# A change to a kernel

A Trainium2 kernel in raw Bass. Each change is traced through the code before it is run; then its result is given, and at the end why.

## The inputs

From the reference program:

~~~python
D_MODEL = 1024
BATCH = 1
SEQ = 256
DEPTH = 2
N_META = 16
HEAD_DIM = 64
N_Q_HEADS = 8
N_KV_HEADS = 2
GROUP = N_Q_HEADS // N_KV_HEADS
ATTN_WIDTH = N_Q_HEADS * HEAD_DIM
KV_WIDTH = N_KV_HEADS * HEAD_DIM
WINDOW = 128
BLOCK = 128
CONV_CH = D_MODEL // 2
CONV_WIDTH = 31
N_BUCKETS = 32
MAX_DISTANCE = 128
D_FF = 2816
N_EXPERTS = 8
TOP_K = 2
D_EXPERT = 1408
N_DENSE = (DEPTH + 1) // 2
N_MOE = DEPTH // 2
ALPHA = (2 * DEPTH) ** 0.25
BETA = (8 * DEPTH) ** -0.25
LN_EPS = 1e-5
Q_END = ATTN_WIDTH
K_END = Q_END + KV_WIDTH
V_END = K_END + KV_WIDTH
GLU_END = V_END + 2 * CONV_CH
GA_END = GLU_END + D_MODEL
GC_END = GA_END + D_MODEL
IN_WIDTH = GC_END
GRID_W = 64
CTX_LEN = 256
N_MIXERS = 2
N_HEADS = 16
HEAD_DIM_2 = D_MODEL // N_HEADS
NA_KH = 8
NA_KW = 16
NA_QCB = NA_KW
NA_KCB = 2 * NA_KW
WA_KV_HEADS = 4
WA_GROUPS = N_HEADS // WA_KV_HEADS
WA_WINDOW = 128
WA_BLOCK = 128
FFN_RES = 0.5
ROPE_BASE = 10000.0
N_MOD = 9
ALPHA_2 = (2 * DEPTH) ** 0.25
NEG_INF = -1e30
def setup_inputs(seed=0):
    out = dict(first_inputs(seed))
    for name, value in second_inputs(seed + 1).items():
        if name != "x":
            out[name + "_2"] = value
    return out
def setup_inputs(seed=0):
    import zlib
    import numpy as np
    out = dict(_drawn_inputs(seed))
    spreads = {}
    factors = {'conv_b': 4.659,
     'conv_ln_g': 14.112,
     'conv_ln_b': 26.286,
     'sinks': 23.664,
     'ctx_2': 121.39,
     'b_mod_2': 7.934,
     'na_rpb_2': 64.0,
     'wa_sinks_2': 143.894,
     'rel_bias': 2.817,
     'c_ctx_2': 3.21}
    for name, (base, spread) in spreads.items():
        noise = np.random.default_rng([zlib.crc32(name.encode()), seed]).standard_normal(out[name].shape)
        drawn = base * np.exp(spread * noise) if base else spread * noise
        out[name] = __import__('jax').numpy.asarray(drawn.astype(out[name].dtype))
    for name, factor in factors.items():
        out[name] = (out[name] * factor).astype(out[name].dtype)
    return out
~~~

## The kernel

This version passes the check below. Parts that the changes do not touch are left out, as marked.

~~~python
import math
from contextlib import ExitStack, nullcontext
import numpy as np
import concourse.bass as bass
import concourse.mybir as mybir
F32 = mybir.dt.float32
F32R = mybir.dt.float32r
U32 = mybir.dt.uint32
ACT = mybir.ActivationFunctionType
ALU = mybir.AluOpType
AX_X = mybir.AxisListType.X
P = 128
D = 1024
KC = D // P
NMETA, SEQ, CTX = 16, 256, 256
L1 = NMETA + SEQ
T2 = SEQ + CTX
TALL = L1 + CTX
# ... lines 19 to 21 left out
HD = 64
SCALE = HD ** -0.5
# ... lines 24 to 28 left out
KCV = CONVC // P
# ... lines 30 to 32 left out
RAW_SLOTS = 4
# ... lines 34 to 37 left out
BANK_SETS = 4
# ... lines 39 to 41 left out
BW = 400
RPB_R, RPB_C = 15, 31
RPB_LEN = 16 * RPB_R * RPB_C
C_ID, C_PERM, C_COS, C_SIN = 0, 128, 256, 512
C_NAM, C_WAM, C_IOTA, C_END = 768, 832, 1344, 1352
# ... lines 47 to 91 left out
        self.name, self.n_iter, self.kinds, self.cols, self.n, self.last = name, n_iter, kinds, cols, len(kinds), last
# ... lines 93 to 113 left out
        per = len(range(r, self.n, RAW_SLOTS))
# ... lines 115 to 132 left out
        before = self.prev if isinstance(i, int) and i == 0 else self
# ... lines 134 to 140 left out
        after = self.n - 1 - max(x for x in range(self.n) if x % BANK_SETS == s)
# ... lines 142 to 144 left out
    ph = {}
    prev = None
    full, down = [W_STEP] * KH, [D_EXP] * KC
    def add(name, n_iter, kinds, cols=None):
# ... lines 149 to 173 left out
        self.sem, self.n, self.off = sem, 0, 0
# ... lines 175 to 181 left out
def build(nc, ins, out, upto=99):
    ph = plan()
    ctx = ExitStack()
    with ctx:
        def sb(name, shape, dt=F32, where=None):
            return (where or ctx).enter_context(nc.sbuf_tensor(name, shape, dt))
        def sem(name):
            return ctx.enter_context(nc.semaphore(name))
# ... lines 190 to 193 left out
        UH = sb("UH", [P, KC, TALL], F32R)
        UL = sb("UL", [P, KC, TALL], F32R)
# ... lines 196 to 199 left out
        CST = sb("CST", [P, C_END])
# ... lines 201 to 207 left out
        EPST = sb("EPST", [P, 1])
        SK1 = sb("SK1", [P, 2, 8])
# ... lines 210 to 220 stand in the diff
        IXF = sb("IXF", [P, 2, 8])
        OH1 = sb("OH1", [P, 2, 8])
        OH2 = sb("OH2", [P, 2, 8])
        GT = sb("GT", [P, 2, 4])
        with ExitStack() as region:
# ... lines 226 to 228 left out
            CB = sb("CB", [P, N_EXP, SEQ], where=region)
            SC4 = sb("SC4", [P, KC, 32, 4], F32R, region)
            MROW = sb("MROW", [4, 2, 256], where=region)
        SIL, HT = SILHT[:, 0:2, :], SILHT[:, 2:4, :]
        CBB = SILHT[:, :, :].rearrange("p a b -> p (a b)").rearrange("p (t e c) -> p t e c", t=2, e=N_EXP)
# ... lines 234 to 254 stand in the diff
            RB = sb("RB", [NBUCK + 1, 8], where=region)
            with ExitStack() as sub:
                Q1 = sb("Q1", [P, 6, L1], where=sub)
                B1 = [sb(f"B1_{q}", [P, 8, n], where=sub) for q, n in enumerate((NMETA, NMETA + P, L1))]
# ... lines 259 to 261 left out
        PS = [ctx.enter_context(nc.psum_tensor(f"PS{b}", [P, 512], F32)) for b in range(8)]
        bias_rows = nc.dram_tensor("bias_rows", (8, 2, P, BW), F32, kind="Internal").ap()
        rpb_rows = nc.dram_tensor("rpb_rows", (64, RPB_LEN), F32, kind="Internal").ap()
        mod_rows = nc.dram_tensor("mod_rows", (4, MOD_STEPS, 256), F32, kind="Internal").ap()
        na_bias = nc.dram_tensor("na_bias", (8, 2, 64, 2, 2, SEQ), F32, kind="Internal").ap()
        IDENT = CST[:, C_ID:C_ID + P]
# ... lines 268 to 277 left out
        s_eva = sem("s_eva")
        s_evd = sem("s_evd")
# ... lines 280 to 295 left out
        s_sc = sem("s_sc")
        s_sb = sem("s_sb")
        s_ex = sem("s_ex")
        s_tp = sem("s_tp")
        s_pt = sem("s_pt")
        s_pv = sem("s_pv")
        s_o = sem("s_o")
# ... lines 303 to 310 stand in the diff
        s_nb = sem("s_nb")
        s_rpb = sem("s_rpb")
# ... lines 313 to 337 left out
        LN_BASE, base = {}, 0
# ... lines 339 to 342 left out
        SIL_BASE, base = {}, 0
# ... lines 344 to 346 left out
        HID_BASE, base = {}, 0
        for n in ("ffn", "moe", "fa0", "fb0", "fa1", "fb1"):
            HID_BASE[n] = base
            base += KH * ph[n].n_iter
        def iterate(eng, p, body):
            if p.last:
                for i in range(p.n_iter):
                    body(i)
# ... lines 355 to 390 stand in the diff
            a.hi = a.qts[-1][0] + a.qts[-1][1]
        def bounds(p, s, h):
# ... lines 393 to 395 left out
        def multiplied(eng, p, i, s):
            eng.wait_ge(s_pc, p.piece(i, s, PIECES - 1) + 1)
        def unit_of(a, u):
            half, qt = divmod(u, len(a.qts))
# ... lines 400 to 407 stand in the diff
        def vec(col, n=1):
            return VEC[:, col:col + n]
# ... lines 410 to 414 left out
        def _(sp):
            def load(p, i, s, src):
                if not (p.prev is None and s < RAW_SLOTS):
                    sp.wait_ge(s_lo, p.raw_user(i, s))
                sp.dma_start(RAW[:, s % RAW_SLOTS, 0:p.cols[s]], src).then_inc(s_raw[s % RAW_SLOTS], 16)
# ... lines 420 to 437 left out
            def bias_tiles(layer):
# ... lines 439 to 446 left out
                for q, (q0, nq) in enumerate(((0, NMETA), (NMETA, P), (NMETA + P, P))):
                    nk = q0 + nq
                    pieces = [(0, 0, NMETA)] + ([(1, NMETA, nk - NMETA)] if q else [])
                    for v, k0, n in pieces:
                        src = bass.AP(tensor=bias_rows.tensor, offset=v * P * BW + L1 - q0 + k0,
# ... lines 452 to 469 left out
            for i in range(DEPTH):
# ... lines 471 to 479 left out
                if i == 0:
                    a = atts["na"]
                    sp.wait_ge(s_nas, 16 * 64)
                    sp.wait_ge(s_pc, ph["naqkv"].p0)
                    with sp.Fori(0, a.inner) as it:
                        sp.wait_ge(s_sb, a.unit0 + it * a.units)
# ... lines 486 to 488 left out
            sp.wait_ge(s_ln, LN_BASE["2b1"] + KC)
            sp.dma_start(out, H[:, :, NMETA:L1]).then_inc(s_out, 16)
            sp.wait_ge(s_out, 16)
        @block.gpsimd
        def _(pool):
# ... lines 494 to 498 left out
            for qr in range(4):
                for h in range(16):
                    src = bass.AP(tensor=rpb_rows.tensor,
                                  offset=h * RPB_R * RPB_C + (7 - qr) * RPB_C + 15,
# ... lines 503 to 540 stand in the diff
                pe.wait_ge(s_lo, p.piece(i, s, h) + 1)
                slot = p.piece_slot(s, h)
                order = [(g, x) for g in range(len(groups)) for x in range(len(groups[g][1]))]
                if arrives:
                    order.sort(key=lambda gx: gx[1])
                for g, x in order:
                    ps, terms, opens, closes = groups[g]
                    if arrives and g == 0:
                        pe.wait_ge(arrives[0], arrives[1][x])
                    col, mh, ml = terms[x]
# ... lines 551 to 555 left out
            def begin(p, i, s):
                if s >= BANK_SETS or p.n_iter > 1:
                    kind, count = p.bank_user(i, s)
                    pe.wait_ge(s_evd if kind == "d" else s_eva, count)
# ... lines 560 to 564 left out
            def pair_step(p, i, s, xh, xl, u=None):
                begin(p, i, s)
                for h in range(PIECES):
                    groups = []
                    for j in range(2):
                        ps = PS[2 * (s % BANK_SETS) + j][:, 0:xh(0).shape[1]]
# ... lines 571 to 611 left out
            def norm(name, src, ones, c0, n, waits):
                b0, cs = LN_BASE[name], (KCV if name.startswith("cv") else KC)
                for sm, v in waits:
                    pe.wait_ge(sm, v)
                for c in range(cs):
                    last = pe.matmul(PS[0][:, 0:n], ones[:, :], src[:, c, c0:c0 + n], start=(c == 0), stop=(c == cs - 1))
                last.then_inc(s_mean, 1)
                for c in range(cs):
                    pe.wait_ge(s_sq, b0 + c + 1)
                    last = pe.matmul(PS[1][:, 0:n], ones[:, :], TMP[:, c % 4, 0:n], start=(c == 0), stop=(c == cs - 1))
# ... lines 622 to 699 stand in the diff
            pe.matmul(PS[1][0:8, 0:BW], RB[:, :], OHT[:, BW:2 * BW], start=True, stop=True).then_inc(s_brow, 1)
            pe.wait_ge(s_brow, 4)
            norm("emb", H, ONES, 0, L1, [(s_x, 32)])
            for i in range(DEPTH):
                c0, n = (0, L1) if i == 0 else (NMETA, SEQ)
                straight(f"win{i}", 0, L1)
                pe.wait_ge(s_eva, ph[f"win{i}"].evacs("a", 0, 15))
# ... lines 707 to 710 left out
                pe.wait_ge(s_atl, atts[f"b{i}"].it0 + 4)
                pe.wait_ge(s_ul, KC * (U_IDX["win0" if i == 0 else "win1"] + 1))
                pe.wait_ge(s_mixl, (KCV + KC) * i + KCV)
                for s in range(p.n):
                    if s >= 2:
                        pe.wait_ge(s_evd, p.evacs("d", 0, s - 1))
                    for b in range(2):
                        groups = [(PS[4 * (s % 2) + 2 * m + b][:, 0:n],
# ... lines 719 to 780 left out
        def _(act):
# ... lines 782 to 802 left out
            def norm(name, src, dst, gcol, c0, n, func=ACT.Identity):
# ... lines 804 to 811 left out
                for c in range(cs):
                    act.wait_ge(s_nrm, b0 + c + 1)
                    act.activation(dst[:, c, c0:c0 + n], src[:, c, c0:c0 + n], func,
                                   bias=vec(gcol + cs + c), scale=vec(gcol + c)).then_inc(s_ln, 1)
# ... lines 816 to 830 left out
            def experts(name, n):
                p = ph[name]
                def body(i):
                    s = 0
                    for k in range(KH):
# ... lines 836 to 842 left out
                        act.wait_ge(s_evd, p.evacs("d", i, s + 1))
                        act.activation(HIDH[:, k, 0:n], HT[:, k % 2, 0:n], ACT.Copy).then_inc(s_hid, 1)
# ... lines 845 to 847 left out
                        if p.kinds[s] == "a":
# ... lines 849 to 853 left out
                            act.activation(MROW[:, k % 2, :], PS[2 * (s % BANK_SETS)][0:4, 0:256], ACT.Copy).then_inc(s_eva, 1)
                            act.wait_ge(s_eva, p.evacs("a", i, s + 1))
# ... lines 856 to 860 left out
                        s += 1
                    if "a" in p.kinds:
# ... lines 863 to 884 stand in the diff
                        col = SK1[:, a.layer, bass.ds(c, 1)] if name[0] == "b" else SK2[:, bass.ds(c, 1)]
                        last = act.activation(ESK[0:nq, b:b + 1], col[0:nq, :], ACT.Exp, bias=NM[0:nq, b:b + 1])
                    last.then_inc(s_ex, 1)
# ... lines 888 to 927 stand in the diff
            act.activation(BROW[:, 0:BW], PS[0][0:8, 0:BW], ACT.Copy).then_inc(s_brow, 1)
            act.activation(BROW[:, BW:2 * BW], PS[1][0:8, 0:BW], ACT.Copy).then_inc(s_brow, 1)
# ... lines 930 to 932 left out
            norm("emb", H, H, V_EMB, 0, L1)
            for i in range(DEPTH):
                c0, n = (0, L1) if i == 0 else (NMETA, SEQ)
# ... lines 936 to 942 stand in the diff
                    if s >= 5:
                        act.wait_ge(s_evd, p.evacs("d", 0, s - 1))
                    act.activation(TMP[:, s % 2, 0:L1], PS[2 * (s % BANK_SETS) + 1][:, 0:L1], ACT.Sigmoid).then_inc(s_sil, 1)
                    ahead(p, 0, s, (1,))
                for s in range(7, 15):
# ... lines 948 to 951 left out
                    last.then_inc(s_eva, 1)
# ... lines 953 to 955 left out
                for c in range(KCV):
                    act.wait_ge(s_ln, LN_BASE[f"cv{i}"] + c + 1)
                    act.activation(UH[:, 4 + c, c0:c0 + n], CONV[:, c, c0:c0 + n], ACT.Copy).then_inc(s_mixh, 1)
# ... lines 959 to 971 left out
                if i == 1:
# ... lines 973 to 979 left out
                    for b in range(4):
                        act.activation(CB[:, 2 * b:2 * b + 2, :].rearrange("p a t -> p (a t)"), PS[4 + b][:, :],
                                       ACT.Copy).then_inc(s_cb, 1)
# ... lines 983 to 986 left out
            for i in range(DEPTH):
# ... lines 988 to 990 left out
                experts(f"fa{i}", T2)
                norm(f"2a{i}", H, H, V_B + 48 * i, NMETA, T2)
                nm = "waqkv" if i else "naqkv"
                make_u(nm, NMETA, T2, True, None)
# ... lines 995 to 1001 stand in the diff
                    attention("na")
# ... lines 1003 to 1009 stand in the diff
                    ahead(p, 0, s)
                norm(f"2n{i}", H, H, V_B + 48 * i + 16, NMETA, nb)
# ... lines 1012 to 1016 left out
        def _(dve):
            own = Tally(s_dve)
            def link(ins):
                own.inc(ins)
                dve.wait_ge(s_dve, own.value)
            class looped:
                def __init__(self, i, n_iter, per):
                    self.i, self.n_iter, self.per = i, n_iter, per
                def __enter__(self):
                    self.n0 = own.n
                    own.off = 0 if isinstance(self.i, int) else self.i * self.per
                def __exit__(self, *a):
                    assert own.n - self.n0 == self.per, (own.n - self.n0, self.per)
                    own.off = 0
                    if not isinstance(self.i, int):
                        own.n = self.n0 + self.per * self.n_iter
            def low(p, i, s, h):
                lo, hi = bounds(p, s, h)
# ... lines 1035 to 1038 left out
            def ahead(p, i, s, pieces=range(PIECES)):
                later = p.step_ahead(i, s)
                for h in pieces if later else ():
                    low(*later, h)
            def norm(name, src, c0, n):
                b0, cs = LN_BASE[name], (KCV if name.startswith("cv") else KC)
# ... lines 1045 to 1079 left out
            def experts(name, c0, n, gate=None):
# ... lines 1081 to 1083 left out
                def body(i):
# ... lines 1085 to 1103 left out
                    for m in range(KC):
                        ahead(p, i, s, (0,))
                        multiplied(dve, p, i, s)
                        ps = PS[2 * (s % BANK_SETS)]
                        if m == 0:
                            dve.wait_ge(s_evd, p.evacs("d", i, s))
                        if moe:
# ... lines 1111 to 1113 left out
                            dve.tensor_tensor(x, x, HT[:, m % 2, 0:n], ALU.add).then_inc(s_evd, 1)
                        elif gate is None:
                            x = H[:, m, c0:c0 + n]
                            dve.tensor_tensor(x, x, ps[:, 0:n], ALU.add).then_inc(s_evd, 1)
# ... lines 1118 to 1126 left out
            def gated(ps, m, n, gate):
                for st, (t0, nt) in enumerate(STREAM):
                    if t0 < NMETA + n:
                        x = H[:, m, t0:t0 + nt]
                        last = dve.scalar_tensor_tensor(x, ps[:, t0 - NMETA:t0 - NMETA + nt], mod(*gate, m, st), x,
                                                        ALU.mult, ALU.add)
                last.then_inc(s_evd, 1)
# ... lines 1134 to 1198 stand in the diff
                        x = HPAD[:, c, c0 + w:c0 + w + n]
                        y = CONV[:, c, c0:c0 + n]
# ... lines 1201 to 1206 left out
                        else:
                            dve.wait_ge(s_dve, own.value - KCV + 1 + c)
                            dve.scalar_tensor_tensor(y, x, tap, y, ALU.mult, ALU.add).then_inc(s_cv, 1)
# ... lines 1210 to 1371 left out
    both = np.stack([g, u], 2).reshape(e, KC, P, 2, KH, P)
# ... lines 1373 to 1436 left out
def kernel(**inputs):
# ... lines 1438 to 1441 left out
    ins = {k: nc.dram_tensor(f"in_{k}", a.shape, F32, kind="ExternalInput").ap() for k, a in arrays.items()}
# ... lines 1443 to 1447 left out
~~~

## The check

Each version is built for the chip and then run in the instruction-level simulator with its race detector on. The run must end, and the outputs must be finite and agree with the reference within bounds. A version can fail by a data race, a semaphore race, a deadlock, NaN or inf, wrong values, a read of memory that it has not written, or a refusal by the build. The simulator fills memory that was never written with NaN and refuses most reads of bytes that still belong to an earlier tile. The race detector takes semaphore waits and drains, with what follows from them, as order. Queue order serves between TensorE's matmuls and transposes, except in the row-tile case below; on another engine it does not order a compute instruction's write after an earlier compute instruction's read, whatever the distance. It also counts as data races, when nothing orders them, two engines on one PSUM bank and 32-partition quadrant, reads included; two matmuls from different row tiles of one tiling mode into one bank and quadrant; and two Pool instructions in which different Q7 cores both read or both write the same 16 partitions, the cores being counted from each operand's start partition. A wait on an engine's compute instruction covers its earlier compute instructions. Most reads of SBUF or PSUM bytes last written under another tensor's name are refused, padding included.

## Change 1, to the kernel above

~~~diff
--- before.py
+++ after.py
@@ -210,11 +210,11 @@
         SK2 = sb("SK2", [P, 16])
         NSK1 = sb("NSK1", [P, 2, 8])
         NSK2 = sb("NSK2", [P, 16])
-        NM = sb("NM", [P, 2])
-        NMX = sb("NMX", [P, 2])
-        DEN = sb("DEN", [P, 2])
-        ESK = sb("ESK", [P, 2])
-        RDEN = sb("RDEN", [P, 2])
+        NM = sb("NM", [P, 4])
+        NMX = sb("NMX", [P, 4])
+        DEN = sb("DEN", [P, 4])
+        ESK = sb("ESK", [P, 4])
+        RDEN = sb("RDEN", [P, 4])
         LG = sb("LG", [P, 2, 8])
         MX8 = sb("MX8", [P, 2, 8])
         IX8 = sb("IX8", [P, 2, 8], U32)
@@ -234,21 +234,18 @@
         with ExitStack() as region:
             QKV = sb("QKV", [P, 24, T2], where=region)
             NB = sb("NB", [P, 2, 2, SEQ], where=region)
-            QS2 = sb("QS2", [P, T2], where=region)
-            KS2 = sb("KS2", [P, T2], where=region)
-            VT2 = sb("VT2", [P, T2], where=region)
-            VS2 = sb("VS2", [P, 4, P], where=region)
-            SB2 = sb("SB2", [P, 2, T2], where=region)
+            QS2 = sb("QS2", [P, 2, T2], where=region)
+            SB2 = sb("SB2", [P, 4, T2], where=region)
             PT2 = sb("PT2", [P, 2, T2], where=region)
             OS2 = sb("OS2", [P, 4, P], where=region)
         with ExitStack() as region:
             SG = sb("SG", [P, 16, L1], where=region)
             HPAD = sb("HPAD", [P, KCV, TAPS - 1 + L1], where=region)
             CONV = sb("CONV", [P, KCV, L1], where=region)
-            QS1 = sb("QS1", [P, L1], where=region)
-            VS1 = sb("VS1", [P, 3, P], where=region)
-            SB1 = sb("SB1", [P, 2, T2], where=region)
-            PT1 = sb("PT1", [P, 2, T2], where=region)
+            QS1 = sb("QS1", [P, 2, L1], where=region)
+            VS1 = sb("VS1", [P, 3 * P], where=region)
+            SB1 = sb("SB1", [P, 4, L1], where=region)
+            PT1 = sb("PT1", [P, 2, 3 * P], where=region)
             OS1 = sb("OS1", [P, 3, P], where=region)
             OHT = sb("OHT", [NBUCK + 1, 2 * BW], where=region)
             BROW = sb("BROW", [8, 2 * BW], where=region)
@@ -303,8 +300,8 @@
         s_ot = sem("s_ot")
         s_ath = sem("s_ath")
         s_atl = sem("s_atl")
+        s_zero = sem("s_zero")
         s_stq = sem("s_stq")
-        s_stk = sem("s_stk")
         s_vt = sem("s_vt")
         s_vs = sem("s_vs")
         s_nbd = sem("s_nbd")
@@ -355,36 +352,48 @@
             else:
                 with eng.Fori(0, p.n_iter) as i:
                     body(i)
-        def pairs_of_heads(eng, a):
+        def pairs_of_heads(eng, a, count):
             if a.name == "b0":
-                return [nullcontext(i) for i in range(a.inner)]
-            return [eng.Fori(0, a.inner)]
+                return [nullcontext(i) for i in range(count)]
+            return [eng.Fori(0, count)]
         class Att:
             pass
         atts = {}
         unit = kvn = its = 0
-        for name, nq, groups, inner, kv_dyn in (
-                ("b0", 3, 1, 4, False), ("b1", 2, 1, 4, False), ("na", 4, 1, 8, True), ("wa", 2, 2, 4, False)):
+        for name, nq, groups, inner, values in (
+                ("b0", 3, 1, 4, 1), ("b1", 2, 1, 4, 1), ("na", 4, 1, 8, 8), ("wa", 2, 2, 4, 2)):
             a = atts[name] = Att()
-            a.name, a.groups, a.inner, a.kv_dyn = name, groups, inner, kv_dyn
+            a.name, a.groups, a.inner, a.values = name, groups, inner, values
             a.units = 2 * nq
             a.unit0, a.it0, a.kv0 = unit, its, kvn
             unit += a.units * groups * inner
             its += groups * inner
-            kvn += groups * (inner if kv_dyn else 1)
+            kvn += values
             if name[0] == "b":
                 a.layer = int(name[1])
                 a.qts = [(0, NMETA), (NMETA, P), (NMETA + P, P)][-nq:]
                 a.keys = [(0, NMETA), (0, NMETA + P), (0, L1)][-nq:]
                 a.vt = [(0, NMETA), (NMETA, P), (NMETA + P, P)]
-                a.qs, a.vs, a.sbf, a.pt, a.os = QS1, VS1, SB1, PT1, OS1
+                a.qs, a.sbf, a.pt, a.os = QS1, SB1, PT1, OS1
+                a.vsrc, a.vdst = [Q1[:, 5, :]], [VS1[:, :]]
+                a.keysof = lambda it, grp, c0, n: Q1[:, 4, c0:c0 + n]
+                a.valuesof = lambda it, grp, nt, col: VS1[0:nt, col:col + HD]
                 a.u0 = 0
             else:
                 a.layer = 0 if name == "na" else 1
                 a.qts = [(0, P), (P, P), (2 * P, P), (3 * P, P)][:nq]
                 a.keys = [(0, T2), (0, T2), (SEQ, CTX), (SEQ, CTX)][:nq]
                 a.vt = [(j * P, P) for j in range(4)]
-                a.qs, a.vs, a.sbf, a.pt, a.os = QS2, VS2, SB2, PT2, OS2
+                a.qs, a.sbf, a.pt, a.os = QS2, SB2, PT2, OS2
+                first_v = 16 if name == "na" else 10
+                a.vsrc = a.vdst = [QKV[:, first_v + v, :] for v in range(values)]
+                if name == "na":
+                    a.keysof = lambda it, grp, c0, n: QKV[:, bass.ds(8 + it, 1), c0:c0 + n].rearrange("p a t -> p (a t)")
+                    a.valuesof = lambda it, grp, nt, col: QKV[0:nt, bass.ds(16 + it, 1), col:col + HD]\
+                        .rearrange("p a t -> p (a t)")
+                else:
+                    a.keysof = lambda it, grp, c0, n: QKV[:, 8 + grp, c0:c0 + n]
+                    a.valuesof = lambda it, grp, nt, col: QKV[0:nt, 10 + grp, col:col + HD]
                 a.u0 = NMETA
             a.sink = name != "na"
             a.lo = a.qts[0][0]
@@ -400,8 +409,15 @@
             k0, nk = a.keys[qt]
             tiles = [j for j, (c, n) in enumerate(a.vt) if c >= k0 and c + n <= k0 + nk]
             return half, qt, k0, nk, tiles
-        def two_ago(a, it, u):
-            return a.unit0 + it * a.units + max(u - 1, 0)
+        def freed(a, it, u, ring):
+            base = a.unit0 + it * a.units
+            if u >= ring:
+                return base + u - ring + 1
+            return base - a.units + max(v for v in range(a.units) if v % ring == u) + 1
+        def later_unit(a, it, u, more):
+            if u < a.units:
+                return it, u
+            return (it + 1, u - a.units) if more else None
         def reach(eng, sm, value):
             if not (isinstance(value, int) and value <= 0):
                 eng.wait_ge(sm, value)
@@ -503,38 +519,47 @@
                                   ap=[[RPB_LEN - 1, 64], [RPB_C, 4], [1, 64]])
                     dst = na_bias[h // 2, qr % 2, :, qr // 2, h % 2, :].rearrange("q (r k) -> q r k", r=4)
                     pool.dma_start(dst, src).then_inc(s_nas, 16)
+            def stage_queries(a, it, src, c0, n):
+                for half in range(2):
+                    reach(pool, s_sc, a.unit0 + it * a.units - (0 if half else a.units // 2))
+                    r = slice(HD * half, HD * half + HD)
+                    pool.tensor_copy(a.qs[r, half, 0:n], src[r, bass.ds(it, 1), c0:c0 + n]
+                                     .rearrange("p a t -> p (a t)")).then_inc(s_stq, 1)
             for i in range(DEPTH):
                 if i == 1:
                     pool.wait_ge(s_pc, ph["win1"].p0)
+                    pool.wait_ge(s_stq, 2 * atts["b1"].it0)
                 pool.memset(HPAD[:, :, 0:TAPS - 1], 0.0).then_inc(s_ms, 1)
                 a = atts[f"b{i}"]
+                pool.memset(QS1[:, :, :], 0.0).then_inc(s_zero, 1)
                 pool.wait_ge(s_eva, ph[f"win{i}"].evacs("a", 0, 3))
-                for loop in pairs_of_heads(pool, a):
+                pool.wait_ge(s_zero, i + 1)
+                for loop in pairs_of_heads(pool, a, a.inner):
                     with loop as it:
-                        reach(pool, s_sc, a.unit0 + it * a.units)
-                        pool.tensor_copy(QS1[:, :], Q1[:, bass.ds(it, 1), :].rearrange("p a t -> p (a t)"))\
-                            .then_inc(s_stq, 1)
+                        stage_queries(a, it, Q1, 0, L1)
             a = atts["na"]
+            pool.wait_ge(s_evd, ph["naqkv"].d0)
+            pool.wait_ge(s_stq, 2 * a.it0)
+            pool.memset(QS2[:, :, :], 0.0).then_inc(s_zero, 1)
             pool.wait_ge(s_eva, ph["naqkv"].evacs("a", 3, 0))
+            pool.wait_ge(s_zero, 3)
             with pool.Fori(0, a.inner) as it:
-                def chunk(first):
-                    return QKV[:, bass.ds(first + it, 1), :].rearrange("p a t -> p (a t)")
-                pool.wait_ge(s_sc, a.unit0 + it * a.units)
-                pool.tensor_copy(QS2[:, :], chunk(0)).then_inc(s_stq, 1)
-                pool.tensor_copy(KS2[:, :], chunk(8)).then_inc(s_stk, 1)
-                pool.wait_ge(s_vt, a.kv0 + it)
-                pool.tensor_copy(VT2[:, :], chunk(16)).then_inc(s_stk, 1)
                 pool.wait_ge(s_nbd, it * 16 + 16)
+                pool.wait_ge(s_stq, 2 * (a.it0 + it))
                 mask = CST[:, C_NAM:C_NAM + 64].rearrange("p (a k) -> p a k", a=1).to_broadcast([P, 16, 64])
                 nbv = NB[:, :, :, :].rearrange("p a h (r k) -> p (a h r) k", r=4)
                 pool.tensor_tensor(nbv, nbv, mask, ALU.add).then_inc(s_nb, 1)
+                pool.wait_ge(s_nb, it + 1)
+                stage_queries(a, it, QKV, 0, T2)
             a = atts["wa"]
+            pool.wait_ge(s_evd, ph["waqkv"].d0)
+            pool.wait_ge(s_stq, 2 * a.it0)
+            pool.memset(QS2[:, :, :], 0.0).then_inc(s_zero, 1)
             pool.wait_ge(s_rope, 10)
+            pool.wait_ge(s_zero, 4)
             for grp in range(a.groups):
-                with pool.Fori(0, a.inner) as it:
-                    pool.wait_ge(s_sc, a.unit0 + (grp * a.inner + it) * a.units)
-                    pool.tensor_copy(QS2[:, 0:SEQ], QKV[:, bass.ds(grp * a.inner + it, 1), 0:SEQ]
-                                     .rearrange("p a t -> p (a t)")).then_inc(s_stq, 1)
+                with pool.Fori(0, a.inner) as i:
+                    stage_queries(a, i + grp * a.inner, QKV, 0, SEQ)
         @block.tensor
         def _(pe):
             def piece_product(p, i, s, h, groups, arrives=None):
@@ -622,78 +647,64 @@
                     last.then_inc(s_sqf, 1)
             def attention(name):
                 a = atts[name]
-                first = name[0] == "b"
-                ksrc = Q1[:, 4, :] if first else KS2[:, :]
-                def values(kv):
-                    if a.kv_dyn:
-                        pe.wait_ge(s_stk, 2 * (kv + 1))
-                        pe.wait_ge(s_vs, a.kv0 + kv)
-                    for j, (c, nt) in enumerate(a.vt):
-                        last = pe.transpose(PS[7][0:nt, j * P:(j + 1) * P], a.vsrc[:, c:c + nt], IDENT)
-                    last.then_inc(s_vt, 1)
-                def scores(it, u):
+                def values():
+                    for v, src in enumerate(a.vsrc):
+                        if v >= 2:
+                            pe.wait_ge(s_vs, a.kv0 + v - 1)
+                        for j, (c, nt) in enumerate(a.vt):
+                            last = pe.transpose(PS[3 + v % 2][0:nt, j * P:(j + 1) * P], src[:, c:c + nt], IDENT)
+                        last.then_inc(s_vt, 1)
+                def scores(it, u, grp):
                     half, qt, k0, nk, _ = unit_of(a, u)
                     q0, nq = a.qts[qt]
-                    r = slice(HD * half, HD * half + HD)
-                    reach(pe, s_sb, two_ago(a, it, u))
-                    pe.matmul(PS[u % 2][0:nq, 0:nk], a.qs[r, q0:q0 + nq], ksrc_of(it)[r, k0:k0 + nk],
+                    if qt == 0:
+                        pe.wait_ge(s_stq, 2 * (a.it0 + it) + half + 1)
+                    reach(pe, s_ex, freed(a, it, u, 3))
+                    pe.matmul(PS[u % 3][0:nq, 0:nk], a.qs[:, half, q0:q0 + nq], a.keysof(it, grp, k0, nk),
                               start=True, stop=True).then_inc(s_sc, 1)
-                def ksrc_of(it):
-                    return a.ksrc
                 def turn(it, u):
                     half, qt, k0, nk, tiles = unit_of(a, u)
                     nq = a.qts[qt][1]
-                    g = a.unit0 + it * a.units + u
-                    pe.wait_ge(s_ex, g + 1)
-                    reach(pe, s_pt, two_ago(a, it, u))
+                    pe.wait_ge(s_ex, a.unit0 + it * a.units + u + 1)
+                    reach(pe, s_pt, freed(a, it, u, 2))
                     for x, j in enumerate(tiles):
                         c, nt = a.vt[j]
-                        last = pe.transpose(PS[2 + u % 2][0:nt, x * P:x * P + nq],
-                                            a.sbf[0:nq, u % 2, c - k0:c - k0 + nt], IDENT[0:nq, 0:nq])
+                        last = pe.transpose(PS[3 + u % 2][0:nt, x * P:x * P + nq],
+                                            a.sbf[0:nq, u % 4, c - k0:c - k0 + nt], IDENT[0:nq, 0:nq])
                     last.then_inc(s_tp, 1)
-                def times_values(it, u, kv):
+                def times_values(it, u, grp):
                     half, qt, k0, nk, tiles = unit_of(a, u)
                     nq = a.qts[qt][1]
-                    g = a.unit0 + it * a.units + u
-                    if u == 0:
-                        pe.wait_ge(s_vs, a.kv0 + kv + 1)
-                    pe.wait_ge(s_pt, g + 1)
-                    reach(pe, s_o, two_ago(a, it, u))
+                    reach(pe, s_o, freed(a, it, u, 2))
+                    pe.wait_ge(s_pt, a.unit0 + it * a.units + u + 1)
                     for x, j in enumerate(tiles):
                         nt = a.vt[j][1]
-                        last = pe.matmul(PS[4 + u % 2][0:nq, 0:HD], a.pt[0:nt, u % 2, x * P:x * P + nq],
-                                         a.vs[0:nt, j, HD * half:HD * half + HD],
+                        last = pe.matmul(PS[5 + u % 2][0:nq, 0:HD], a.pt[0:nt, u % 2, x * P:x * P + nq],
+                                         a.valuesof(it, grp, nt, j * P + HD * half),
                                          start=(x == 0), stop=(x == len(tiles) - 1))
                     last.then_inc(s_pv, 1)
+                def pair(i, grp, more):
+                    it = i + grp * a.inner
+                    for u in range(a.units):
+                        turn(it, u)
+                        later = later_unit(a, it, u + 3, more)
+                        if later:
+                            scores(*later, grp)
+                        times_values(it, u, grp)
+                    pe.wait_ge(s_o, a.unit0 + it * a.units + a.units)
+                    reach(pe, s_atl, a.it0 + it)
+                    for q, (q0, nq) in enumerate(a.qts):
+                        last = pe.transpose(PS[7][:, q0:q0 + nq], a.os[0:nq, q, :], IDENT[0:nq, 0:nq])
+                    last.then_inc(s_ot, 1)
+                values()
+                pe.wait_ge(s_vs, a.kv0 + a.values)
                 for grp in range(a.groups):
-                    if first:
-                        a.ksrc, a.vsrc = Q1[:, 4, :], Q1[:, 5, :]
-                    elif a.kv_dyn:
-                        a.ksrc, a.vsrc = KS2[:, :], VT2[:, :]
-                    else:
-                        a.ksrc, a.vsrc = QKV[:, 8 + grp, :], QKV[:, 10 + grp, :]
-                    if not a.kv_dyn:
-                        if grp:
-                            pe.wait_ge(s_vs, a.kv0 + grp)
-                        values(grp)
-                    for loop in pairs_of_heads(pe, a):
+                    for u in range(3):
+                        scores(grp * a.inner, u, grp)
+                    for loop in pairs_of_heads(pe, a, a.inner - 1):
                         with loop as i:
-                            it = i + grp * a.inner
-                            if a.kv_dyn:
-                                values(it)
-                            pe.wait_ge(s_stq, a.it0 + it + 1)
-                            scores(it, 0)
-                            scores(it, 1)
-                            for u in range(a.units):
-                                turn(it, u)
-                                if u + 2 < a.units:
-                                    scores(it, u + 2)
-                                times_values(it, u, it if a.kv_dyn else grp)
-                            pe.wait_ge(s_o, a.unit0 + it * a.units + a.units)
-                            reach(pe, s_atl, a.it0 + it)
-                            for q, (q0, nq) in enumerate(a.qts):
-                                last = pe.transpose(PS[6][:, q0:q0 + nq], a.os[0:nq, q, :], IDENT[0:nq, 0:nq])
-                            last.then_inc(s_ot, 1)
+                            pair(i, grp, True)
+                    pair(a.inner - 1, grp, False)
             pe.wait_ge(s_ms, 3)
             pe.wait_ge(s_const, 16 * 10)
             pe.matmul(PS[0][0:8, 0:BW], RB[:, :], OHT[:, 0:BW], start=True, stop=True).then_inc(s_brow, 1)
@@ -863,22 +874,21 @@
                         for b in range(2):
                             act.wait_ge(s_mr[b], (i + 1) * 16 * len(range(b, MOD_PER_EXPERT, 2)))
                 iterate(act, p, body)
-            def copy_step(p, i, s, dsts, n):
+            def copy_step(p, i, s, dsts, n, scale=1.0):
                 ahead(p, i, s, (0,))
                 multiplied(act, p, i, s)
-                act.activation(dsts[0], PS[2 * (s % BANK_SETS)][:, 0:n], ACT.Copy)
-                act.activation(dsts[1], PS[2 * (s % BANK_SETS) + 1][:, 0:n], ACT.Copy).then_inc(s_eva, 1)
+                act.activation(dsts[0], PS[2 * (s % BANK_SETS)][:, 0:n], ACT.Copy, scale=scale)
+                act.activation(dsts[1], PS[2 * (s % BANK_SETS) + 1][:, 0:n], ACT.Copy, scale=scale).then_inc(s_eva, 1)
                 ahead(p, i, s, (1,))
             def attention(name):
                 a = atts[name]
                 def exps(it, u):
                     half, qt, k0, nk, _ = unit_of(a, u)
                     nq = a.qts[qt][1]
-                    b = u % 2
-                    g = a.unit0 + it * a.units + u
-                    act.wait_ge(s_sb, g + 1)
-                    reach(act, s_o, two_ago(a, it, u))
-                    last = act.activation(a.sbf[0:nq, b, 0:nk], a.sbf[0:nq, b, 0:nk], ACT.Exp, bias=NM[0:nq, b:b + 1],
+                    b = u % 4
+                    reach(act, s_o, freed(a, it, u, 4))
+                    act.wait_ge(s_sb, a.unit0 + it * a.units + u + 1)
+                    last = act.activation(a.sbf[0:nq, b, 0:nk], PS[u % 3][0:nq, 0:nk], ACT.Exp, bias=NM[0:nq, b:b + 1],
                                           accum_out=DEN[0:nq, b:b + 1])
                     if a.sink:
                         c = 2 * it + half
@@ -888,40 +898,45 @@
                 def copy_turned(it, u):
                     half, qt, k0, nk, tiles = unit_of(a, u)
                     nq = a.qts[qt][1]
-                    g = a.unit0 + it * a.units + u
-                    act.wait_ge(s_tp, g + 1)
-                    reach(act, s_pv, two_ago(a, it, u))
+                    reach(act, s_pv, freed(a, it, u, 2))
+                    act.wait_ge(s_tp, a.unit0 + it * a.units + u + 1)
                     if nq == P and all(a.vt[j][1] == P for j in tiles):
-                        act.activation(a.pt[:, u % 2, 0:len(tiles) * P], PS[2 + u % 2][:, 0:len(tiles) * P],
+                        act.activation(a.pt[:, u % 2, 0:len(tiles) * P], PS[3 + u % 2][:, 0:len(tiles) * P],
                                        ACT.Copy).then_inc(s_pt, 1)
                     else:
                         for x, j in enumerate(tiles):
                             nt = a.vt[j][1]
                             last = act.activation(a.pt[0:nt, u % 2, x * P:x * P + nq],
-                                                  PS[2 + u % 2][0:nt, x * P:x * P + nq], ACT.Copy)
+                                                  PS[3 + u % 2][0:nt, x * P:x * P + nq], ACT.Copy)
                         last.then_inc(s_pt, 1)
-                def values(it, kv):
-                    act.wait_ge(s_vt, a.kv0 + kv + 1)
-                    reach(act, s_pv, a.unit0 + it * a.units)
-                    for j, (c, nt) in enumerate(a.vt):
-                        last = act.activation(a.vs[0:nt, j, :], PS[7][0:nt, j * P:(j + 1) * P], ACT.Copy)
-                    last.then_inc(s_vs, 1)
+                def values():
+                    for v, dst in enumerate(a.vdst):
+                        act.wait_ge(s_vt, a.kv0 + v + 1)
+                        if all(nt == P for _, nt in a.vt):
+                            last = act.activation(dst, PS[3 + v % 2][:, :], ACT.Copy)
+                        else:
+                            for j, (c, nt) in enumerate(a.vt):
+                                last = act.activation(dst[0:nt, j * P:(j + 1) * P], PS[3 + v % 2][0:nt, j * P:(j + 1) * P],
+                                                      ACT.Copy)
+                        last.then_inc(s_vs, 1)
+                def pair(i, grp, more):
+                    it = i + grp * a.inner
+                    for u in range(a.units):
+                        copy_turned(it, u)
+                        later = later_unit(a, it, u + 2, more)
+                        if later:
+                            exps(*later)
+                    act.wait_ge(s_ot, a.it0 + it + 1)
+                    act.activation(UH[:, bass.ds(it, 1), a.u0 + a.lo:a.u0 + a.hi].rearrange("p a t -> p (a t)"),
+                                   PS[7][:, a.lo:a.hi], ACT.Copy).then_inc(s_ath, 1)
+                values()
                 for grp in range(a.groups):
-                    if not a.kv_dyn:
-                        values(grp * a.inner, grp)
-                    for loop in pairs_of_heads(act, a):
+                    for u in range(2):
+                        exps(grp * a.inner, u)
+                    for loop in pairs_of_heads(act, a, a.inner - 1):
                         with loop as i:
-                            it = i + grp * a.inner
-                            if a.kv_dyn:
-                                values(it, it)
-                            exps(it, 0)
-                            for u in range(a.units):
-                                if u + 1 < a.units:
-                                    exps(it, u + 1)
-                                copy_turned(it, u)
-                            act.wait_ge(s_ot, a.it0 + it + 1)
-                            act.activation(UH[:, bass.ds(it, 1), a.u0 + a.lo:a.u0 + a.hi].rearrange("p a t -> p (a t)"),
-                                           PS[6][:, a.lo:a.hi], ACT.Copy).then_inc(s_ath, 1)
+                            pair(i, grp, True)
+                    pair(a.inner - 1, grp, False)
             act.wait_ge(s_const, 16 * 10)
             act.activation(SCF[:, :, :], CC[:, :, :], ACT.Silu).then_inc(s_silc, 1)
             act.wait_ge(s_brow, 2)
@@ -936,7 +951,7 @@
                 p = ph[f"win{i}"]
                 make_u(f"win{i}", 0, L1, False, "emb" if i == 0 else "b0")
                 for s in range(3):
-                    copy_step(p, 0, s, (Q1[:, 2 * s, :], Q1[:, 2 * s + 1, :]), L1)
+                    copy_step(p, 0, s, (Q1[:, 2 * s, :], Q1[:, 2 * s + 1, :]), L1, SCALE if s < 2 else 1.0)
                 for s in range(3, 7):
                     ahead(p, 0, s, (0,))
                     multiplied(act, p, 0, s)
@@ -995,7 +1010,10 @@
                 scale_h(nm, NMETA, nb)
                 p = ph[nm]
                 if i == 0:
-                    with act.Fori(0, p.n_iter) as it:
+                    for s in range(4):
+                        copy_step(p, 0, s, (QKV[:, 2 * s, :], QKV[:, 2 * s + 1, :]), T2, SCALE)
+                    with act.Fori(0, p.n_iter - 1) as later:
+                        it = later + 1
                         for s in range(4):
                             copy_step(p, it, s, [QKV[:, bass.ds(it * 8 + 2 * s + j, 1), :].rearrange("p a t -> p (a t)")
                                                  for j in range(2)], T2)
@@ -1003,7 +1021,7 @@
                 else:
                     for s in range(6):
                         n = SEQ if s < 4 else T2
-                        copy_step(p, 0, s, (QKV[:, 2 * s, 0:n], QKV[:, 2 * s + 1, 0:n]), n)
+                        copy_step(p, 0, s, (QKV[:, 2 * s, 0:n], QKV[:, 2 * s + 1, 0:n]), n, SCALE if s < 4 else 1.0)
                     attention("wa")
                 p = ph[f"wo{i}"]
                 for s in range(4):
@@ -1134,65 +1152,69 @@
             def attention(name):
                 a = atts[name]
                 first = name[0] == "b"
+                def has_bias(u):
+                    return first or unit_of(a, u)[3] == T2
                 def biased(it, u):
                     half, qt, k0, nk, _ = unit_of(a, u)
                     q0, nq = a.qts[qt]
-                    b = u % 2
-                    g = a.unit0 + it * a.units + u
-                    dve.wait_ge(s_sc, g + 1)
-                    reach(dve, s_tp, two_ago(a, it, u))
-                    ps = PS[b]
-                    if first:
-                        bt = B1[qt + 3 - len(a.qts)]
-                        bias = bt[0:nq, bass.ds(2 * it + half, 1), 0:nk].rearrange("p a t -> p (a t)")
-                        ins_ = dve.scalar_tensor_tensor(a.sbf[0:nq, b, 0:nk], ps[0:nq, 0:nk], SCALE, bias,
-                                                        ALU.mult, ALU.add)
-                    else:
-                        nbias = SEQ if nk == T2 else 0
-                        if nbias:
-                            bias = NB[:, qt, half, :] if name == "na" else CST[:, C_WAM + SEQ * qt:C_WAM + SEQ * (qt + 1)]
-                            dve.scalar_tensor_tensor(a.sbf[:, b, 0:SEQ], ps[:, 0:SEQ], SCALE, bias, ALU.mult, ALU.add)
-                        ins_ = dve.tensor_scalar(a.sbf[:, b, nbias:nk], ps[:, nbias:nk], SCALE, None, ALU.mult)
-                    link(ins_)
+                    b = u % 4
+                    reach(dve, s_ex, freed(a, it, u, 4))
+                    dve.wait_ge(s_sc, a.unit0 + it * a.units + u + 1)
+                    ps = PS[u % 3]
+                    if has_bias(u):
+                        n = nk if first else SEQ
+                        if first:
+                            bt = B1[qt + 3 - len(a.qts)]
+                            bias = bt[0:nq, bass.ds(2 * it + half, 1), 0:nk].rearrange("p a t -> p (a t)")
+                        elif name == "na":
+                            bias = NB[:, qt, half, :]
+                        else:
+                            bias = CST[:, C_WAM + SEQ * qt:C_WAM + SEQ * (qt + 1)]
+                        link(dve.tensor_tensor(ps[0:nq, 0:n], ps[0:nq, 0:n], bias, ALU.add))
                     if a.sink:
-                        link(dve.tensor_reduce(NMX[0:nq, b:b + 1], a.sbf[0:nq, b, 0:nk], AX_X, ALU.max, negate=True))
+                        link(dve.tensor_reduce(NMX[0:nq, b:b + 1], ps[0:nq, 0:nk], AX_X, ALU.max, negate=True))
                         nsk = NSK1[:, a.layer, bass.ds(2 * it + half, 1)] if first else NSK2[:, bass.ds(2 * it + half, 1)]
                         dve.tensor_tensor(NM[0:nq, b:b + 1], NMX[0:nq, b:b + 1], nsk[0:nq, :], ALU.min).then_inc(s_sb, 1)
                     else:
-                        dve.tensor_reduce(NM[0:nq, b:b + 1], a.sbf[0:nq, b, 0:nk], AX_X, ALU.max,
+                        dve.tensor_reduce(NM[0:nq, b:b + 1], ps[0:nq, 0:nk], AX_X, ALU.max,
                                           negate=True).then_inc(s_sb, 1)
                 def scaled(it, u):
                     half, qt, k0, nk, _ = unit_of(a, u)
                     nq = a.qts[qt][1]
-                    b = u % 2
-                    g = a.unit0 + it * a.units + u
-                    dve.wait_ge(s_ex, g + 1)
+                    b = u % 4
                     if a.sink:
                         link(dve.tensor_tensor(DEN[0:nq, b:b + 1], DEN[0:nq, b:b + 1], ESK[0:nq, b:b + 1], ALU.add))
                     link(dve.reciprocal(RDEN[0:nq, b:b + 1], DEN[0:nq, b:b + 1]))
-                    dve.wait_ge(s_pv, g + 1)
-                    dve.tensor_scalar(a.os[0:nq, qt, HD * half:HD * half + HD], PS[4 + b][0:nq, 0:HD],
+                    dve.wait_ge(s_pv, a.unit0 + it * a.units + u + 1)
+                    dve.tensor_scalar(a.os[0:nq, qt, HD * half:HD * half + HD], PS[5 + u % 2][0:nq, 0:HD],
                                       RDEN[0:nq, b:b + 1], None, ALU.mult).then_inc(s_o, 1)
-                per = a.units * (2 + 2 * a.sink)
+                def pair(i, grp, more):
+                    it = i + grp * a.inner
+                    reach(dve, s_ot, a.it0 + it)
+                    for u in range(a.units):
+                        later = later_unit(a, it, u + 3, more)
+                        if later:
+                            if name == "na" and later[1] == 0:
+                                dve.wait_ge(s_nb, later[0] + 1)
+                            biased(*later)
+                        dve.wait_ge(s_ex, a.unit0 + it * a.units + u + 1)
+                        scaled(it, u)
+                    dve.wait_ge(s_ath, a.it0 + it + 1)
+                    uu = slice(a.u0 + a.lo, a.u0 + a.hi)
+                    dve.tensor_tensor(UL[:, bass.ds(it, 1), uu].rearrange("p a t -> p (a t)"),
+                                      PS[7][:, a.lo:a.hi],
+                                      UH[:, bass.ds(it, 1), uu].rearrange("p a t -> p (a t)").bitcast(F32),
+                                      ALU.subtract).then_inc(s_atl, 1)
+                per = sum(has_bias(u) + 1 + 2 * a.sink for u in range(a.units))
+                if name == "na":
+                    dve.wait_ge(s_nb, 1)
                 for grp in range(a.groups):
-                    for loop in pairs_of_heads(dve, a):
-                        with loop as i, looped(i, a.inner, per):
-                            it = i + grp * a.inner
-                            if name == "na":
-                                dve.wait_ge(s_nb, it + 1)
-                            biased(it, 0)
-                            biased(it, 1)
-                            reach(dve, s_ot, a.it0 + it)
-                            for u in range(a.units):
-                                if u + 2 < a.units:
-                                    biased(it, u + 2)
-                                scaled(it, u)
-                            dve.wait_ge(s_ath, a.it0 + it + 1)
-                            uu = slice(a.u0 + a.lo, a.u0 + a.hi)
-                            dve.tensor_tensor(UL[:, bass.ds(it, 1), uu].rearrange("p a t -> p (a t)"),
-                                              PS[6][:, a.lo:a.hi],
-                                              UH[:, bass.ds(it, 1), uu].rearrange("p a t -> p (a t)").bitcast(F32),
-                                              ALU.subtract).then_inc(s_atl, 1)
+                    for u in range(3):
+                        biased(grp * a.inner, u)
+                    for loop in pairs_of_heads(dve, a, a.inner - 1):
+                        with loop as i, looped(i, a.inner - 1, per):
+                            pair(i, grp, True)
+                    pair(a.inner - 1, grp, False)
             def conv(layer, c0, n, lo, hi):
                 for w in range(lo, hi):
                     for c in range(KCV):
~~~

### Trace

1. Hunks in order.
- NM, NMX, DEN, ESK, RDEN go from 2 to 4 columns.
- QS2/QS1 gain a half axis. KS2, VT2, VS2 go. SB1/SB2 get 4 slots; PT1 and VS1 are reshaped.
- s_stk is replaced by s_zero.
- `Att` gains `values`, `vsrc`, `vdst`, `keysof`, `valuesof`; `kvn += values`.
- `two_ago` becomes `freed` and `later_unit`.
- Pool: zero QS, stage each half, extra waits.
- PE: scores on PS0-2, turns on PS3-4, values on PS5-6, output turn on PS7; units run across pairs; values are turned up front.
- ACT: `scale` in `copy_step`, exps read PSUM, V copied in place; the na projection's first iteration is peeled.
- DVE: bias added in PSUM, reduce from PSUM, last pair peeled.

2. Space. Region 2: QS2 +2048, SB2 +4096, three removed tensors -6144: net 0. Region 3: QS1 +1088, SB1 4352 against 4096 is +256, PT1 3072 against 4096 is -1024: net +320. The small tensors add 40 bytes. Growth is tiny.

3. Units are b0 6, b1 4, na 8, wa 4, so unit0 is 0, 24, 40, 104 and it0 is 0, 4, 8, 16. kv0 is 0, 1, 2, 10.

4. Does `freed` name the true last user of a slot across pairs? Ring 3, units 8: u=0 takes max(0,3,6)=6, value base-1; u=1 takes 7, base; u=2 takes 5, base-2. Units 4: u=0 takes 3, base; u=1 gives base-2; u=2 gives base-1. Ring 4, units 6: u=0 takes 4, base-1; u=1 takes 5, base; u=2 takes 2, base-3. All match `u % ring`. In the first pair at unit0=0, where base is 0, the values are at most 0 and `reach` skips them.

5. Deadlock, units 4, PE at u=1: `scores(it+1,0)` needs exps(it,3). ACT issues that after copy_turned(it,1), which needs turn(it,1), already issued. exps(it,3) needs biased(it,3), which DVE ran at u=0 after scores(it,3), issued at PE u=0. DVE at u=1 then waits for scores(it+1,0). No cycle.

6. Units 6, the tightest: exps(it+1,0) at ACT u=4 waits s_o base+5, i.e. scaled(it,4). DVE first runs biased(it+1,1), needing s_ex base+6 (exps(it,5), ACT u=3) and scores(it+1,1), at PE u=4 needing exps(it,4). PE then runs times_values(it,4), needing copy_turned(it,4), already done. At u=5, exps(it+1,1) waits scaled(it,5); biased(it+1,2) needs only scores(it+1,2), whose bank wait is exps(it,5). It proceeds.

7. Units 8 with NB: SP reloads NB after s_sb reaches biased(it,7), which is DVE u=4. DVE waits `s_nb` for it+1 only at u=5; Pool stages after it, and PE needs that only at u=5. Last pair: `more` False makes `later_unit` return None past the end, so nothing waits for an absent pair.

8. PSUM sharing. Scores bank: PE, s_sc, DVE, s_sb, ACT, s_ex, PE. PS3/4 start with V turns; PE waits `s_vs` at `a.kv0 + a.values` before any turn. PS5/6 wait on s_o. PS7: ACT reads, DVE waits s_ath before reading, PE waits s_atl. No two engines meet there.

9. DVE against itself: queue order does not cover write after read. RDEN[b] rewritten by unit u was read by unit u-4; DVE waits s_ex(u), and exps(u) waited s_o of that unit. NMX[b]: `reach(dve, s_ex, freed(a, it, u, 4))` follows exps that waited s_sb. DEN and ESK are rewritten by ACT after s_o. SB slots: s_o follows pv, pt and tp. OS: `s_ot` at pair start.

10. Tally: a pair links has_bias + sink in `biased` and sink + 1 in `scaled`, each unit once through the rotation, which equals `per`. The loop count inner-1 matches `looped(i, a.inner - 1, per)`.

11. Pool. Could half 1, starting at partition 64, clash with other Q7 cores' work? Core 0 serves 64-79 there, while core 4 does in a full memset. Memset before copy: `pool.wait_ge(s_zero, ...)` at 1, 2, 3, 4. Copy before a full instruction: `s_stq` waits of 8 at i=1, 16 at na, 32 at wa, and per trip before the NB add; `s_nb` follows it. Two halves touch disjoint partitions. Covered; the Trainium skill's GPSIMD page likewise says that consecutive Pool instructions are no barrier between Q7 cores.

12. Staging against PE reads: half 0 waits s_sc at base - units/2, exactly the previous pair's half 0; half 1 waits base. PE waits s_stq 2*(it0+it)+half+1 at qt 0. Other-half rows stay zero, so K=128 gives the right score. QS2 is zeroed anew for wa, and QS1 for b1. The memsets at b1, na and wa follow s_pc or s_evd of the preceding phase; b0's sits beside the early HPAD memset. Other region tenants are partly left out.

13. Values. SCALE is on b chunks 0-3, na iteration 0 (chunks 0-7), wa steps 0-3: all queries. Biases stay unscaled, as before. In-place V: ACT writes QKV after s_vt, so PE's reads are done; columns j*P + HD*half index token tile j. wa rope lies behind s_stq, since Pool waits `s_rope` 10.

14. Removed waits: PE's s_stk at na also meant that the projection had been evacuated. What now precedes `values()` reading QKV[:, 16+v] and writing PS3? For b, `pe.wait_ge(s_eva, ph[f"win{i}"].evacs("a", 0, 15))` does. At wa the former code already read QKV[:, 10] unguarded inside `attention`, so a wait must stand at that call. The call sites for na and wa are left out; nothing printed shows it missing.

15. Operands: the DVE add has one PSUM input and fp32 output, which is legal by the PSUM page of the Trainium skill; the other input is SBUF. ACT reading PSUM is legal. PE's keys and values for na take a register-held offset on the moving operand; the same `bass.ds` form serves other engines here, and nothing printed forbids it. Integer 0 in `copy_step` goes on to `step_ahead`, which is left out.

16. After attention, PE has itself waited s_ex, s_pt and s_o for every unit, so PS0-6 are free; PS7 rests on s_atl, waited for before the mix products.

17. No printed line shows a fault. The riskiest access is PE's first V transpose at na, whose closing wait is left out; next are the Pool half copies, closed by the s_zero, s_stq and s_nb waits. The forecast is a pass, with a data race at na as the main alternative.

Verdict before the run: it passes the check (chance of passing: 73 in 100).

### Result

The version passed the check.

## Why change 1 passed

A near version failed with a data race:

~~~text
PsumBankConflict: PSUM bank conflict (core 0): PE WRITE(PS6) and the earlier DVE READ(PS6) both use PSUM bank 6, partitions 0-31, and nothing orders them: the earlier instruction is DVE instruction #204 and engine PE is only synchronized with DVE instructions through #198.
Prior Instruction I-17937 : DVE TensorScalarPtr wait:S[s_pv]>=1 out=[dt.float32@OS1_set:[[384, 16], [1, 64]]] in=[dt.float32@PS6_set:[[512, 16], [1, 64]], dt.float32@RDEN_set:[[4, 16], [1, 1]]] op0=AluOpType.mult reverse0=False op1=AluOpType.bypass reverse1=False apply_transpose=False is_tensor_scalar_addr=False is_scalar_tensor_tensor=False is_tensor_tensor_scan=False negate_second_output=False  update:S[s_o]++1
[cut]
~~~

From that version to this one (the hunks that bear on the fault; 15 others are left out):

~~~diff
--- before.py
+++ after.py
@@ -671,9 +676,9 @@
                     half, qt, k0, nk, tiles = unit_of(a, u)
                     nq = a.qts[qt][1]
-                    reach(pe, s_o, freed(a, it, u, 4))
+                    reach(pe, s_o, freed(a, it, u, 2))
                     pe.wait_ge(s_pt, a.unit0 + it * a.units + u + 1)
                     for x, j in enumerate(tiles):
                         nt = a.vt[j][1]
-                        last = pe.matmul(PS[6][0:nq, (u % 4) * HD:(u % 4 + 1) * HD], a.pt[0:nt, u % 2, x * P:x * P + nq],
+                        last = pe.matmul(PS[5 + u % 2][0:nq, 0:HD], a.pt[0:nt, u % 2, x * P:x * P + nq],
                                          a.valuesof(it, grp, nt, j * P + HD * half),
                                          start=(x == 0), stop=(x == len(tiles) - 1))
@@ -1178,5 +1187,5 @@
                     link(dve.reciprocal(RDEN[0:nq, b:b + 1], DEN[0:nq, b:b + 1]))
                     dve.wait_ge(s_pv, a.unit0 + it * a.units + u + 1)
-                    dve.tensor_scalar(a.os[0:nq, qt, HD * half:HD * half + HD], PS[6][0:nq, b * HD:(b + 1) * HD],
+                    dve.tensor_scalar(a.os[0:nq, qt, HD * half:HD * half + HD], PS[5 + u % 2][0:nq, 0:HD],
                                       RDEN[0:nq, b:b + 1], None, ALU.mult).then_inc(s_o, 1)
                 def pair(i, grp, more):
~~~

The easiest place to break was the value product's PSUM banks, because PE starts unit u+1's product while DVE may still be reading unit u's result.

In this version units alternate: PE writes `PS[5 + u % 2]`, DVE reads the same expression, and `reach(pe, s_o, freed(a, it, u, 2))` holds unit u until unit u-2's read is done. In b0's first pair, units 0 and 1 need no wait and use PS5 and PS6; unit 2 waits for `s_o` 1, which is unit 0's read of PS5. Across pairs every unit count is even, so ring 2 keeps alternating.

The near version gave four units different columns of one bank, `PS[6][0:nq, (u % 4) * HD:(u % 4 + 1) * HD]`, and waited with ring 4. For units 0 to 3 of the first pair that wait is at most 0 and is skipped. The message's DVE read of PS6 spans 16 partitions and waits on `s_pv` >= 1, so it is `scaled` of b0's unit 0. The PE write is not identified; it is likely unit 1's product.

The deciding rule is the Trainium skill's PSUM page: two engines conflict by bank and quadrant, so disjoint columns do not help. The message applies the same rule. Chip behaviour of either version: not run.

The trace in hindsight. Step 8 decided it with "PS5/6 wait on s_o", which is right but thin: step 4 worked rings 3 and 4 and never ring 2, which guards these banks.

Step 9 is false in "RDEN[b] rewritten by unit u was read by unit u-4": with 6 units, slot 0 at u=0 was last read by unit 4 of the previous pair, two units back, and slot 2 by unit 2, six back. `freed` handles both, so the conclusion stands. The space, base, tally and `s_stq` numbers recount correctly.

Step 14 rested on left-out call sites of `attention`, and step 16 on left-out `s_atl` waits for na and wa. The pass settles both doubts for the simulator only.

To carry over. When a change rings matmul results that another engine reads, check that the ring length in the wait counts PSUM banks; column slots inside one bank and quadrant do not separate PE's write from the other engine's read.
